# A change to a kernel

A Trainium2 kernel in raw Bass. Each change is traced through the code before it is run; then its result is given, and at the end why.

## The inputs

From the reference program:

~~~python
D_MODEL = 2048
BATCH = 1
SEQ = 256
DEPTH = 1
N_MEM = 256
MLA_HEADS = 16
QK_NOPE_DIM = 128
QK_ROPE_DIM = 64
V_HEAD_DIM = 128
KV_LORA_RANK = 512
QK_HEAD_DIM = QK_NOPE_DIM + QK_ROPE_DIM
SOFTMAX_SCALE = QK_HEAD_DIM ** -0.5
ROPE_THETA = 10000.0
Q_BLOCK = 128
LRU_WIDTH = D_MODEL
LRU_BLOCKS = 16
LRU_BLOCK_DIM = LRU_WIDTH // LRU_BLOCKS
LRU_CONV_WIDTH = 4
LRU_C = 8.0
X_HEADS = 4
X_HEAD_DIM = 128
D_FF = 5632
FFN_CONV_WIDTH = 3
EPS = 1e-6
Q_COLS = MLA_HEADS * QK_HEAD_DIM
IN_SIZES = (Q_COLS, KV_LORA_RANK, QK_ROPE_DIM, LRU_WIDTH, LRU_WIDTH, D_MODEL, D_MODEL)
IN_COLS = sum(IN_SIZES)
IN_SPLIT_IDX = tuple(int(v) for v in np.cumsum(IN_SIZES)[:-1])
kernel_name = "hybrid_mla_rglru_gated_merge_layer"
~~~

The reference program's inputs, by name, type and shape:

~~~text
x: float32 [1, 256, 2048]
mem: float32 [1, 256, 2048]
positions: int32 [1, 256]
g_pre_mix: float32 [1, 2048]
g_post_mix: float32 [1, 2048]
w_in: float32 [1, 2048, 11840]
g_ckv: float32 [1, 512]
w_ukv: float32 [1, 512, 4096]
w_o_mla: float32 [1, 2048, 2048]
w_conv_lru: float32 [1, 4, 2048]
b_conv_lru: float32 [1, 2048]
w_rg: float32 [1, 16, 128, 128]
b_rg: float32 [1, 16, 128]
w_ig: float32 [1, 16, 128, 128]
b_ig: float32 [1, 16, 128]
lru_lambda: float32 [1, 2048]
w_o_lru: float32 [1, 2048, 2048]
w_out: float32 [1, 2048, 2048]
g_pre_x: float32 [1, 2048]
g_post_x: float32 [1, 2048]
g_mem: float32 [1, 2048]
w_cq: float32 [1, 2048, 512]
w_ck: float32 [1, 2048, 512]
w_cv: float32 [1, 2048, 512]
w_co: float32 [1, 512, 2048]
g_pre_ffn: float32 [1, 2048]
g_post_ffn: float32 [1, 2048]
w_up: float32 [1, 2048, 11264]
w_fconv: float32 [1, 3, 11264]
b_fconv: float32 [1, 11264]
w_down: float32 [1, 5632, 2048]
~~~

## The kernel

This version passes the check below. Parts that the changes do not touch are left out, as marked.

~~~python
from contextlib import ExitStack
import concourse.bass as bass
from concourse import mybir
F32 = mybir.dt.float32
F32R = mybir.dt.float32r
I32 = mybir.dt.int32
ALU = mybir.AluOpType
ACT = mybir.ActivationFunctionType
AX = mybir.AxisListType.X
P = 128
D = 2048
T = 256
KT = D // P
# ... lines 14 to 21 left out
EPS = 1e-6
SLOTS = 4
LEAD = 2
OFF_CKV = HEADS * QH
OFF_LX = OFF_CKV + RANK + ROPE
OFF_LY = OFF_LX + D
OFF_GM = OFF_LY + D
OFF_GL = OFF_GM + D
X_BANKS = [5, 6, 7, 1, 2]
# ... lines 31 to 37 stand in the diff
SCALE = QH ** -0.5
TERMS = [(0, 0), (1, 0), (0, 1)]
XSCALE = 128 ** -0.5
Q_ORDER = [1, 2, 0]
NEG = -1e30
G_PRE_MIX, G_POST_MIX, G_PRE_X, G_POST_X, G_MEM, G_PRE_FFN, G_POST_FFN, B_CONV = range(0, 128, 16)
W_CONV, B_RG, B_IG, LAM, G_CKV = 128, 192, 208, 224, 240
W_F, B_F = 256, 640
class Phase:
    def __init__(self, after, trips, ends, crosses=True):
        self.trips, self.ends, self.n = trips, ends, len(ends)
# ... lines 49 to 73 left out
class Tally:
    def __init__(self, eng, sem):
        self.eng, self.sem, self.n, self.off = eng, sem, 0, 0
    def mark(self, ins):
        ins.then_inc(self.sem, 1)
        self.n += 1
        return ins
    def now(self):
        return self.off + self.n
    def wait(self):
        self.eng.wait_ge(self.sem, self.now())
    def link(self, ins):
        self.mark(ins)
        self.wait()
# ... lines 88 to 94 left out
PH_OL = Phase(PH_LRU, 4, [0, 0, 0, 2] * 2, crosses=False)
# ... lines 96 to 98 left out
PH_CV = Phase(PH_CQ, 1, [0, 2, 0, 2])
PH_CO = Phase(PH_CV, 1, [0] * 4)
PH_UP, PH_DN, _last = [], [], PH_CO
# ... lines 102 to 106 left out
def build(nc, a, out):
# ... lines 108 to 117 left out
    with ExitStack() as ctx:
        def sb(name, shape, dt=F32):
            return ctx.enter_context(nc.sbuf_tensor(name, shape, dt))
        def sem(name):
            return ctx.enter_context(nc.semaphore(name))
# ... lines 123 to 125 left out
        asp = sb("asp", [P, KT, 2 * T], F32R)
        big_a = sb("big_a", [P, KT, T])
        big_b = sb("big_b", [P, KT, T])
        scr = sb("scr", [P, 4096])
        cr = sb("cr", [P, 4, T])
        par = sb("par", [P, 6 * P])
        ident = sb("ident", [P, P])
        ones = sb("ones", [P, P])
# ... lines 134 to 138 left out
        nst = sb("nst", [P, 4, 20])
        ps = ctx.enter_context(nc.psum_tensor("ps", [P, 8, 512], F32))
        def s(c, n=1):
            return scr[:, c * T:(c + n) * T]
        a_tok = big_a[:, :, :].rearrange("p (m k) t -> p m (k t)", m=2)
        b_tok = big_b[:, :, :].rearrange("p (m k) t -> p m (k t)", m=2)
# ... lines 145 to 147 left out
        yg = scr[:, :].rearrange("p (m d) -> p m d", m=2)
        PROW = scr[:, 0:6 * P].rearrange("p (t c) -> p t c", c=P)
        GROW = scr[:, 6 * P:7 * P]
        ckv_tok = scr[:, 0:4 * T].rearrange("p (m d) -> p m d", m=2)
# ... lines 152 to 154 left out
        PR = [scr[:, 384 * e:384 * e + 384] for e in range(2)]
        PT = [scr[:, 2048 + 384 * e:2048 + 384 * e + 384] for e in range(2)]
        QRAW, QROPE, ROTT = s(11), s(12), s(13)
        QN = [s(14), s(15)]
        VC = scr[:, 768:1280].rearrange("p (m e d) -> p m e d", m=2, e=2)
        KC = [cur[:, e * T:(e + 1) * T] for e in range(2)]
        GW = cur[:, :].rearrange("p (g e j) -> p g e j", g=2, e=2)
        XR, XC, RG, IG = ([s(n), s(n + 1)] for n in (0, 2, 4, 6))
        TH, SQT, RC, YY = ([s(n), s(n + 1)] for n in (8, 10, 12, 14))
        OLG = [s(0, 2), s(2, 2)]
        CVT = scr[:, 0:4 * T].rearrange("p (m d) -> p m d", m=2)
        CKT = [s(12 + j) for j in range(4)]
        RR = s(11)
# ... lines 168 to 173 stand in the diff
        HID = [s(12), s(13)]
        landed = [sem(f"landed{n}") for n in range(SLOTS)]
        hi_done, lo_done, gemm_step = sem("hi_done"), sem("lo_done"), sem("gemm_step")
        cross_done, tile_out = sem("cross_done"), sem("tile_out")
        dve_self, pool_self = sem("dve_self"), sem("pool_self")
        x_in = [sem(f"x_in{n}") for n in range(8)]
        par_in, pos_in, gate_w_in, mem_in, x2_in = (
            sem(n) for n in ("par_in", "pos_in", "gate_w_in", "mem_in", "x2_in"))
        out_stored = sem("out_stored")
        consts_made, prow_zero, mask_made = sem("consts_made"), sem("prow_zero"), sem("mask_made")
        lam_exp, kv_cur = sem("lam_exp"), sem("kv_cur")
        g_in0, g_turned, g_ready = sem("g_in0"), sem("g_turned"), sem("g_ready")
        par_turned, par_ready = sem("par_turned"), sem("par_ready")
        x_sq, x_scaled, x_turned, x_hi, x_lo = (sem(n) for n in ("x_sq", "x_scaled", "x_turned", "x_hi", "x_lo"))
        ckv_mm, ckv_sq, ckv_out, ckv_scaled, ckv_turned, ckv_hi, ckv_lo = (
            sem(n) for n in ("ckv_mm", "ckv_sq", "ckv_out", "ckv_scaled", "ckv_turned", "ckv_hi", "ckv_lo"))
        var_ready, root_ready = sem("var_ready"), sem("root_ready")
        angle_ready, table_ready = sem("angle_ready"), sem("table_ready")
        rot_done, roped = sem("rot_done"), sem("roped")
        scores_done, neg_max, exps_done, sums_inv, probs_ready, probs_turned, probs_copied, pv_done, o_hi, o_lo = (
            sem(n) for n in ("scores_done", "neg_max", "exps_done", "sums_inv", "probs_ready", "probs_turned",
                             "probs_copied", "pv_done", "o_hi", "o_lo"))
        conv_done, gates_mm, gates_act, lru_t, lru_root, lru_a, lru_scan, y_act, hrg, hrg_hi, hrg_lo = (
            sem(n) for n in ("conv_done", "gates_mm", "gates_act", "lru_t", "lru_root", "lru_a", "lru_scan",
                             "y_act", "hrg", "hrg_hi", "hrg_lo"))
        lru_rc = sem("lru_rc")
        merged_out, m_turned, m_hi, m_lo = sem("merged_out"), sem("m_turned"), sem("m_hi"), sem("m_lo")
        mem_sq, mem_scaled, mem_turned, mem_hi, mem_lo = (
            sem(n) for n in ("mem_sq", "mem_scaled", "mem_turned", "mem_hi", "mem_lo"))
        rms_ready = sem("rms_ready")
        g_mix_in, wo_mm, wo_sq, wo_gain = (sem(n) for n in ("g_mix_in", "wo_mm", "wo_sq", "wo_gain"))
# ... lines 205 to 212 stand in the diff
        fin_sq, fin_out = sem("fin_sq"), sem("fin_out")
        def wo_ready(eng, n):
            if n % 4 == 3:
                eng.wait_ge(gemm_step, PH_WO.g0 + 8 * (n // 4 + 1))
            else:
                eng.wait_ge(wo_mm, 3 * (n // 4) + n % 4 + 1)
        def co_ready(eng, n):
            if n == 7:
                eng.wait_ge(gemm_step, PH_CO.g_end)
            else:
                eng.wait_ge(co_mm, n + 1)
        def wo_cols(n):
            return n // 2 % 2, slice((n // 4) * 1024 + (n % 2) * 512, (n // 4) * 1024 + (n % 2 + 1) * 512)
        def quarter(b):
            return slice(b * 512, (b + 1) * 512)
        def load_x(eng, m):
            for b in range(4):
                eng.dma_start(a_tok[:, m, quarter(b)], x_tok[:, m, quarter(b)]).then_inc(x_in[4 * m + b], 16)
        def load_rows(eng, rows):
            eng.wait_ge(prow_zero, 1)
            for tile, at, name in rows:
                src = a[name]
                if name == "w_fconv":
                    for kk in range(3):
                        eng.dma_start(PROW[0:2 * FT, tile + kk, :], src[0, kk].rearrange("(r c) -> r c", c=P)).then_inc(par_in, 16)
                    continue
                if name == "w_conv_lru":
                    src = src[0].rearrange("k (r c) -> (k r) c", c=P)
                elif name in ("b_rg", "b_ig"):
                    src = src[0]
                else:
                    src = src[0].rearrange("(r c) -> r c", c=P)
                n = src.shape[0]
                eng.dma_start(PROW[at:at + n, tile, :], src).then_inc(par_in, 16)
        def xst(h, n):
            at = 64 + 8 * h + 2 * n
# ... lines 249 to 258 left out
        def rounds(eng, ph, body, first_apart=False, last_apart=False):
            first, n = int(first_apart), ph.trips - last_apart
            if first_apart:
                body(0)
            if n - first == 1:
                body(first)
            else:
                with eng.Fori(first, n) as i:
                    body(i)
            if last_apart:
                body(ph.trips - 1)
        @block.sync
        def _(sp):
# ... lines 272 to 349 left out
            sp.dma_start(g_row, a["g_post_ffn"].to_broadcast([P, D])).then_inc(g_in, 16)
            for m in range(2):
                for b in range(4):
                    sp.wait_ge(fin_out, 4 * m + b + 1)
                    cols = slice(b * 512, (b + 1) * 512)
                    sp.dma_start(out_tok[:, m, cols], out_sb[:, m, cols]).then_inc(out_stored, 16)
            sp.wait_ge(out_stored, 128)
        @block.tensor
        def _(pe):
# ... lines 359 to 371 left out
            def feature_tile(ph, i, c, j, bank, slot, lhs, k0, kn, src, first, last, note):
                for k in range(kn):
                    x = src[:, k0 + k, :]
                    f, l = first and k == 0, last and k == kn - 1
                    parts = [1, 0] if l and not f else [0, 1]
                    for n, part in enumerate(parts):
                        w = T if part else 2 * T
                        mm = pe.matmul(ps[:, bank, 0:w], lhs(part, k), x[:, 0:w], start=(f and part == 0),
# ... lines 380 to 382 left out
            def token_tile(ph, bank, m, rhs, k0, kn, src, first, last, note):
                for k in range(kn):
                    f, l = first and k == 0, last and k == kn - 1
                    parts = [1, 0] if l and not f else [0, 1]
                    for n, part in enumerate(parts):
                        x = src[:, k0 + k, part * T + m * P:part * T + m * P + P]
                        if part:
                            o, r = ps[:, bank, 0:T], rhs(k, False)
                        else:
                            o, r = ps[:, bank, :], rhs(k, True)
                        mm = pe.matmul(o, x, r, start=(f and part == 0), stop=(l and n == 1))
                if note:
# ... lines 395 to 405 stand in the diff
                        ready(8 * h + k)
                    f, l = h == 0 and k == 0, h == 1 and k == 7
                    feature_tile(ph, i, c, 2 * u + j, 2 * u + j, c, lambda part, _, k=k, j=j: wtile(c, part, 8, k, j * P),
                                 8 * h + k, 1, src, f, l, l or (h == 0 and j == 1 and k == 7))
            def wide_unit(ph, i, u, src, between=None, ready=None):
                for c in (2 * u, 2 * u + 1):
                    wide_piece(ph, i, c, src, ready, paced=ready is not None)
                    if between:
                        between(c)
            def rows_mm(bank, src, k, m, c, cols, first, last):
                for t, (part, low) in enumerate(TERMS):
                    mm = pe.matmul(ps[:, bank, :], src[:, k, low * T + m * P:low * T + (m + 1) * P], wsp[:, c, part, cols],
                                   start=(first and t == 0), stop=(last and t == 2))
                return mm
            def token_piece(ph, i, c, src, banks, back=4):
# ... lines 421 to 436 left out
            pe.transpose(ps[:, 4, 0:P], GROW, ident[:, :]).then_inc(g_turned, 1)
# ... lines 438 to 486 left out
            def turn_ckv():
# ... lines 488 to 490 left out
                for j in range(RT):
                    for m in range(2):
                        at = (j % 2) * T + m * P
# ... lines 494 to 613 left out
            for p in range(16):
# ... lines 615 to 619 left out
                pair = (2 * (p % 8), 2 * (p % 8) + 1)
                for m, k in [(m, k) for m in range(2) for k in pair] if p == 0 else [(m, k) for k in pair for m in range(2)]:
                    if p == 0 and k == 0:
                        pe.wait_ge(tile_out, PH_OL.t_end - 2 + 2 * m)
                    for b in range(2):
                        at = (k % 2) * 1024 + b * 512
# ... lines 626 to 648 left out
            for c in range(4):
                wide_piece(PH_CQ, 0, c, hsp, ready=lambda k: pe.wait_ge(x2_lo, k + 1))
# ... lines 651 to 671 left out
            for c in range(4):
                arrive(PH_CV, 0, c)
                u, h = c // 2, c % 2
                for m in range(2):
# ... lines 676 to 680 left out
                    for k in range(8):
                        f, l = h == 0 and k == 0, h == 1 and k == 7
                        token_tile(PH_CV, 2 * u + m, m, lambda _, two, k=k: rhs(k, two), 8 * h + k, 1, asp, f, l,
                                   l or (h == 0 and m == 1 and k == 7))
                if c == 0:
                    for h in range(XH):
                        x_scores(h)
                if c == 1:
                    for h in range(XH):
                        x_turn(h)
# ... lines 691 to 749 stand in the diff
                def dn_mm(c, k, m, b, first, last):
                    return rows_mm(4 * m + b, hsp, k, m, c, quarter(b), first, last)
                if n:
                    pe.wait_ge(y_out, 8 * n)
                for k in range(fn - 4):
                    i, c = k // 4, k % 4
                    arrive(dn, i, c)
                    pe.wait_ge(hid_lo, f0 + k + 1)
                    for m in (1, 0):
                        if k == 0 and m == 0:
                            pe.wait_ge(tile_out, up.t_end)
# ... lines 761 to 763 left out
                i, last_ks = dn.trips - 1, range(fn - 4, fn)
# ... lines 765 to 784 left out
        def _(act):
            load_x(act, 1)
            def root(n, out_, in_, scale=1.0):
                act.wait_ge(var_ready, n)
                act.activation(out_, in_, ACT.Sqrt, scale=scale).then_inc(root_ready, 1)
            def hi(ph, i, c):
                p0 = ph.p0 + c
                if isinstance(i, int) and ph.p(i, c) >= PIECES:
                    return
                if c >= SLOTS and c - SLOTS < ph.n:
                    act.wait_ge(gemm_step, ph.g(i, ph.used[c - SLOTS]))
                elif not isinstance(i, int) or ph.g(i, 0) > 0:
                    act.wait_ge(gemm_step, ph.g(i, 0))
                act.wait_ge(landed[p0 % SLOTS], ph.landed(i, c))
                n = piece_size(ph, c)
                act.activation(wsp[:, p0 % SLOTS, 0, 0:n], raw[:, p0 % SLOTS, 0:n], ACT.Copy).then_inc(hi_done, 1)
            def cross(ph, i, j, slot=None, bank=None, scaled=None):
                slot = j % 4 if slot is None else slot
                bank = j % 4 if bank is None else bank
# ... lines 804 to 815 left out
            for b in range(4):
                for m in range(2):
                    act.wait_ge(x_in[4 * m + b], 16)
                    act.activation(b_tok[:, m, quarter(b)], a_tok[:, m, quarter(b)], ACT.Square,
                                   accum_out=nst[:, 3, 4 * m + b:4 * m + b + 1]).then_inc(x_sq, 1)
# ... lines 821 to 823 left out
            def x_high(ks):
                for k in ks:
                    act.wait_ge(x_turned, k - k % 2 + 2)
                    act.activation(hsp[:, k, 0:T], ps[:, X_BANKS[k // 2 % 5], (k % 2) * T:(k % 2 + 1) * T], ACT.Copy,
                                   scale=par[:, G_PRE_MIX + k:G_PRE_MIX + k + 1]).then_inc(x_hi, 1)
# ... lines 829 to 848 left out
            for j in range(RT):
                act.wait_ge(ckv_turned, j - j % 2 + 2)
                act.activation(asp[:, j, 0:T], ps[:, 5 + j // 2, (j % 2) * T:(j % 2 + 1) * T], ACT.Copy,
                               scale=par[:, G_CKV + j:G_CKV + j + 1]).then_inc(ckv_hi, 1)
# ... lines 853 to 869 left out
            def attention(u, ph, i, between):
# ... lines 871 to 875 left out
                for e in range(2):
                    act.wait_ge(neg_max, u * 2 + e + 1)
                    for q in range(2):
                        n = 2 * e + q
                        blk = PR[e][:, P * q:P * q + P * (q + 1)]
                        act.activation(blk, blk, ACT.Exp, bias=st[:, 12 + n:13 + n],
                                       accum_out=st[:, 16 + n:17 + n]).then_inc(exps_done, 1)
# ... lines 883 to 964 left out
            def o_lru(i):
                first, last = (isinstance(i, int) and i == n for n in (0, PH_OL.trips - 1))
# ... lines 967 to 981 left out
            def mem_high(ks):
                for k in ks:
                    act.wait_ge(mem_turned, k - k % 2 + 2)
                    act.activation(asp[:, k, 0:T], ps[:, 4 + (k // 2) % 4, (k % 2) * T:(k % 2 + 1) * T], ACT.Copy,
                                   scale=par[:, G_MEM + k:G_MEM + k + 1]).then_inc(mem_hi, 1)
            def square(out_, in_, norm, m, b):
                return act.activation(out_, in_, ACT.Square, accum_out=nst[:, norm, 4 * m + b:4 * m + b + 1])
# ... lines 989 to 1010 left out
            def x2_high(ks):
                for k in ks:
                    act.wait_ge(x2_turned, k - k % 2 + 2)
                    act.activation(hsp[:, k, 0:T], ps[:, 4 + (k // 2) % 4, (k % 2) * T:(k % 2 + 1) * T], ACT.Copy,
                                   scale=par[:, G_PRE_X + k:G_PRE_X + k + 1]).then_inc(x2_hi, 1)
            def x2_square(ns):
                for n in ns:
# ... lines 1018 to 1021 left out
                    square(junk[n % 2], a_tok[:, m, quarter(b)], 1, m, b).then_inc(x2_sq, 1)
            for c in range(4):
                hi(PH_CK, 0, c + LEAD)
                if c == 0:
# ... lines 1026 to 1028 left out
                    act.dma_start(g_res, a["g_post_x"].to_broadcast([P, D])).then_inc(g_x_in, 16)
# ... lines 1030 to 1045 left out
            def x_exps(h):
                act.wait_ge(neg_max, HEADS + h + 1)
                for q in range(2):
                    act.activation(XP[h][:, q, :], ps[:, 4 + h, q * T:(q + 1) * T], ACT.Exp,
                                   bias=xst(h, 1)[:, q:q + 1], scale=nst[:, 1, 16 + q:17 + q], accum_out=xst(h, 2)[:, q:q + 1]).then_inc(exps_done, 1)
            def x_copy(h):
                act.wait_ge(probs_turned, HEADS + h + 1)
                act.activation(XP[h], ps[:, 4 + h, :].rearrange("p (m t) -> p m t", m=2), ACT.Copy).then_inc(probs_copied, 1)
            def co_hi(h):
                act.wait_ge(pv_done, HEADS // 2 + h + 1)
                act.activation(hsp[:, h, 0:T], ps[:, 4 + h, 0:T], ACT.Copy).then_inc(o_hi, 1)
            for c in range(4):
                hi(PH_CV, 0, c + LEAD)
# ... lines 1059 to 1065 left out
                        x_copy(h)
            for h in range(2):
                co_hi(h)
            for e in range(2):
                cross(PH_CV, 0, 2 + e)
            hi(PH_CO, 0, 2)
# ... lines 1072 to 1084 stand in the diff
                    if 4 * m + b >= 2:
# ... lines 1086 to 1114 stand in the diff
                    pair(0)
# ... lines 1116 to 1125 stand in the diff
                    for e in range(2):
                        act.wait_ge(up_conv, i * 4 + 2 * f0 + e + 1)
# ... lines 1128 to 1134 stand in the diff
                        act.activation(hsp[:, bass.ds(i * 2 + e, 1), 0:T].rearrange("p a t -> p (a t)"), HID[e],
# ... lines 1136 to 1143 stand in the diff
                def dn_round(i):
                    for c in range(4):
                        hi(dn, i, c + LEAD)
                rounds(act, dn, dn_round, last_apart=(n == len(GROUPS) - 1))
            act.wait_ge(lo_done, PIECES)
            for m in range(2):
                for b in range(4):
                    act.wait_ge(y_out, 8 * (len(GROUPS) - 1) + 4 * m + b + 1)
                    act.activation(sq_junk[:, b * 512:(b + 1) * 512], y_tok[:, m, b * 512:(b + 1) * 512], ACT.Square,
                                   accum_out=st[:, 40 + 4 * m + b:41 + 4 * m + b]).then_inc(fin_sq, 1)
                root(9 + m, st[:, 4 + m:5 + m], st[:, 2 + m:3 + m])
        @block.vector
        def _(dve):
            own = Tally(dve, dve_self)
            def lo(ph, i, c):
                p0 = ph.p0 + c
                if isinstance(i, int) and ph.p(i, c) >= PIECES:
                    return
                dve.wait_ge(hi_done, ph.p(i, c) + 1)
                n, slot = piece_size(ph, c), p0 % SLOTS
                dve.tensor_tensor(wsp[:, slot, 1, 0:n], raw[:, slot, 0:n], wsp[:, slot, 0, 0:n].bitcast(F32),
                                  ALU.subtract).then_inc(lo_done, 1)
            def add(ph, i, j, dst, slot=None, bank=None):
                slot = j % 4 if slot is None else slot
                bank = j % 4 if bank is None else bank
# ... lines 1169 to 1172 left out
            def small_rms(n, src_sem, count):
                dve.wait_ge(src_sem, count)
                dve.tensor_scalar(st[:, 2:4], st[:, 0:2], 1.0 / D, EPS, ALU.mult, ALU.add).then_inc(var_ready, 1)
                dve.wait_ge(root_ready, n)
                newton(st[:, 2:4], st[:, 4:6], st[:, 6:8], st[:, 26:28])
            def newton(v, root_, r0, r):
                own.link(dve.reciprocal(r0, root_))
                own.link(dve.tensor_tensor(r, r0, r0, ALU.mult))
                own.link(dve.tensor_tensor(r, r, v, ALU.mult))
                own.link(dve.tensor_scalar(r, r, -0.5, 1.5, ALU.mult, ALU.add))
                ins = dve.tensor_tensor(r, r, r0, ALU.mult)
                ins.then_inc(rms_ready, 1)
                rms_n[0] += 1
                dve.wait_ge(rms_ready, rms_n[0])
            rms_n = [0]
            def tok_rms(n, norm, ms, sq_sem, count):
                v, root_, r0, r = (nst[:, norm, at + ms.start:at + ms.stop] for at in (8, 10, 12, 14))
                dve.wait_ge(sq_sem, count)
                own.link(dve.tensor_reduce(v, nst[:, norm, 0:8].rearrange("p (m b) -> p m b", m=2)[:, ms, :], AX, ALU.add))
                dve.tensor_scalar(v, v, 1.0 / D, EPS, ALU.mult, ALU.add).then_inc(var_ready, 1)
                dve.wait_ge(root_ready, n)
                newton(v, root_, r0, r)
# ... lines 1195 to 1231 left out
            for to in (0, 64):
                ins = dve.tensor_tensor(KRAW[to:to + 64, :], ps[64:P, 4, 0:T], cr[64:P, 3, :], ALU.add)
# ... lines 1234 to 1264 left out
            def q_out(ph, i):
# ... lines 1266 to 1268 left out
                for n, b in enumerate(Q_ORDER):
                    dve.wait_ge(cross_done, ph.x(i, n) + 1)
                    if b == 0:
                        ins = dve.tensor_tensor(QN[0], ps[:, b, 0:T], cr[:, n, :], ALU.add)
                    else:
                        for src, dst, to in moves[b]:
                            ins = dve.tensor_tensor(dst[to, :], ps[src, b, 0:T], cr[src, n, :], ALU.add)
# ... lines 1276 to 1287 left out
            e_, s_, s2, p_ = st[:, 48:64], st[:, 32:48], st[:, 64:80], st[:, 80:96]
# ... lines 1289 to 1349 left out
            def lru(i):
# ... lines 1351 to 1360 left out
                for d in (1, 2, 3):
                    for e in range(2):
                        dve.wait_ge(dve_self, own.now() - 1 + (e if d == 3 else 0))
                        ins = dve.scalar_tensor_tensor(out=XC[e][:, d:T], in0=XR[e][:, 0:T - d],
# ... lines 1365 to 1398 left out
            def o_lru(i):
                first, last = (isinstance(i, int) and i == n for n in (0, PH_OL.trips - 1))
# ... lines 1401 to 1423 left out
            def wo_gains(ns):
                for n in ns:
                    dve.wait_ge(wo_sq, n + 1)
                    m, cols = wo_cols(n)
                    dve.tensor_tensor(b_tok[:, m, cols], ps[:, n, :], g_res[:, cols], ALU.mult).then_inc(wo_gain, 1)
            def make_diag(norm, m):
                dve.tensor_scalar(diag[m], ident[:, :], nst[:, norm, 14 + m:15 + m], None, ALU.mult).then_inc(diag_made, 1)
# ... lines 1431 to 1468 left out
            for c in range(4):
# ... lines 1470 to 1475 left out
                if c == 2:
                    tok_rms(5, 1, slice(0, 2), x2_sq, 8)
                    dve.tensor_scalar(nst[:, 1, 16:18], nst[:, 1, 14:16], XSCALE, None, ALU.mult).then_inc(x2_scale, 1)
                    dve.tensor_scalar(nst[:, 1, 18:20], nst[:, 1, 14:16], -XSCALE, None, ALU.mult).then_inc(x2_scale, 1)
            def x_max(h):
# ... lines 1481 to 1483 left out
                dve.tensor_tensor(xst(h, 1), xst(h, 0), nst[:, 1, 18:20], ALU.mult).then_inc(neg_max, 1)
# ... lines 1485 to 1490 left out
            def co_lo(h):
                dve.wait_ge(o_hi, HEADS // 2 + h + 1)
                dve.tensor_tensor(hsp[:, h, T:2 * T], ps[:, 4 + h, 0:T], hsp[:, h, 0:T].bitcast(F32), ALU.subtract).then_inc(o_lo, 1)
# ... lines 1494 to 1503 left out
            for h in range(2):
                co_lo(h)
            for e in range(2):
                add(PH_CV, 0, 2 + e, CVT[:, e, T:2 * T]).then_inc(tile_out, 1)
            lo(PH_CO, 0, 2)
# ... lines 1509 to 1547 stand in the diff
                    def unit(v):
                        for e in range(2):
                            dve.wait_ge(tile_out, up.t(i, 2 * v + e) + 1)
                            dve.tensor_tensor(UR[2 * v + e], cr[:, 2 * v + e, :], RR, ALU.mult).then_inc(up_ready, 1)
                        for e in range(2):
                            m = i * 2 + f0 + e + v * FT
                            dve.wait_ge(up_bias, i * 4 + 2 * f0 + 2 * v + e + 1)
                            buf, src = UC[2 * v + e], UR[2 * v + e]
                            own.mark(dve.scalar_tensor_tensor(out=buf[:, 1:T], in0=src[:, 0:T - 1], scalar=col(W_F + P, m),
                                                              in1=buf[:, 1:T], op0=ALU.mult, op1=ALU.add))
                        for e in range(2):
                            m = i * 2 + f0 + e + v * FT
                            dve.wait_ge(dve_self, own.now() - 1 + e)
# ... lines 1561 to 1594 stand in the diff
                        m = hsp[:, bass.ds(i * 2 + e, 1), :].rearrange("p a t -> p (a t)")
                        dve.tensor_tensor(m[:, T:2 * T], HID[e], m[:, 0:T].bitcast(F32), ALU.subtract).then_inc(hid_lo, 1)
                    assert own.n == base[0] + 4
# ... lines 1598 to 1605 stand in the diff
                own.n, own.off = base[0] + 4 * up.trips, 0
                def dn_y(m, b):
                    if n < len(GROUPS) - 1 and (m, b) == (1, 3):
                        dve.wait_ge(gemm_step, dn.g_end)
                    else:
                        dve.wait_ge(dn_done, 7 * n + 4 * m + b + 1)
                    y, src = y_tok[:, m, b * 512:(b + 1) * 512], ps[:, 4 * m + b, :]
                    if n == 0:
                        dve.tensor_copy(y, src).then_inc(y_out, 1)
                    else:
                        dve.tensor_tensor(y, y, src, ALU.add).then_inc(y_out, 1)
                with dve.Fori(0, dn.trips - 1) as i:
                    for c in range(4):
                        lo(dn, i, c + LEAD)
                lo(dn, dn.trips - 1, 2)
                lo(dn, dn.trips - 1, 3)
# ... lines 1622 to 1628 left out
            def gain(m, b):
                cols = slice(b * 512, (b + 1) * 512)
                dve.wait_ge(y_out, 8 * (len(GROUPS) - 1) + 4 * m + b + 1)
                own.mark(dve.tensor_tensor(yg[:, m, cols], y_tok[:, m, cols], g_row[:, cols], ALU.mult))
            def fin_rms(m):
                v, root_, r0, r = (st[:, at + m:at + m + 1] for at in (2, 4, 6, 26))
                dve.wait_ge(fin_sq, 4 * m + 4)
                own.link(dve.tensor_reduce(st[:, 48 + m:49 + m], st[:, 40 + 4 * m:44 + 4 * m], AX, ALU.add))
                dve.tensor_scalar(v, st[:, 48 + m:49 + m], 1.0 / D, EPS, ALU.mult, ALU.add).then_inc(var_ready, 1)
                dve.wait_ge(root_ready, 9 + m)
                newton(v, root_, r0, r)
            def fin(m, b):
                cols = slice(b * 512, (b + 1) * 512)
                dve.scalar_tensor_tensor(out=out_sb[:, m, cols], in0=yg[:, m, cols], scalar=st[:, 26 + m:27 + m],
                                         in1=x3_tok[:, m, cols], op0=ALU.mult, op1=ALU.add).then_inc(fin_out, 1)
# ... lines 1644 to 1660 left out
        def _(pool):
# ... lines 1662 to 1711 left out
            for (f0, fn), up in zip(GROUPS, PH_UP):
                def up_round(i):
                    for e in range(2):
                        done = i * 2 + f0 + e
                        pool.wait_ge(gelu_done, done + 1)
                        pool.wait_ge(up_conv, i * 4 + 2 * f0 + 2 + e + 1)
                        if not isinstance(i, int) or f0:
                            pool.wait_ge(hid_lo, i * 2 + f0)
                        pool.tensor_tensor(HID[e], UC[e], UC[2 + e], ALU.mult).then_inc(hid_out, 1)
# ... lines 1721 to 1739 left out
~~~

## The check

Each version is built for the chip and then run in the instruction-level simulator with its race detector on. The run must end, and the outputs must be finite and agree with the reference within bounds. A version can fail by a data race, a semaphore race, a deadlock, NaN or inf, wrong values, a read of memory that it has not written, or a refusal by the build. The simulator fills memory that was never written with NaN and refuses most reads of bytes that still belong to an earlier tile.

## Change 1, to the kernel above

~~~diff
--- before.py
+++ after.py
@@ -31,7 +31,7 @@
 X_LATER = [(4, 5), (6, 7, 8, 9), (10, 11, 12, 13, 14, 15)]
 X2_TURNS = [range(0), range(8), range(8, 12), range(12, 16)]
 X2_EVICTS = [range(0), range(0), range(8), range(8, 12)]
-X3_BANKS = [[(0, 0, 4), (1, 4, 4), (2, 8, 4), (3, 12, 4)], [(4, 0, 2), (5, 2, 2), (6, 4, 3), (7, 7, 3), (2, 10, 3), (3, 13, 3)]]
+X3_BANKS = [2, 3, 4, 5, 6, 7, 2, 3]
 TWO_PI = (6.28125, 0.0019350051879882812, 3.019916050561733e-07)
 MAGIC = 12582912.0
 PI = 3.141592653589793
@@ -168,6 +168,7 @@
         g_res = scr[:, 4 * T:12 * T]
         junk, junk3 = ([scr[:, n * T:(n + 2) * T] for n in at] for at in ((0, 2), (12, 14)))
         diag = [mask[:, m * P:(m + 1) * P] for m in range(2)]
+        x3_junk = scr[:, 0:2048]
         CQ = [big_b[:, j, :] for j in range(XH)]
         XP = [big_b[:, n:n + 2, :] for n in (4, 6, 8, 10)]
         UR, UC = [s(0), s(1), s(4), s(5)], [s(2), s(3), s(6), s(7)]
@@ -205,8 +206,8 @@
         x2_out, x2_sq, x2_scale, x2_turned, x2_hi, x2_lo = (
             sem(n) for n in ("x2_out", "x2_sq", "x2_scale", "x2_turned", "x2_hi", "x2_lo"))
         g_x_in, co_mm, co_sq, co_gain, diag_made = (sem(n) for n in ("g_x_in", "co_mm", "co_sq", "co_gain", "diag_made"))
-        x3_turned, x3_hi, x3_lo, x3_out, x3_sq, rr_mm = (
-            sem(n) for n in ("x3_turned", "x3_hi", "x3_lo", "x3_out", "x3_sq", "rr_mm"))
+        x3_turned, x3_hi, x3_lo, x3_sq, rr_mm = (sem(n) for n in ("x3_turned", "x3_hi", "x3_lo", "x3_sq", "rr_mm"))
+        x3_out = [sem(f"x3_out{m}") for m in range(2)]
         up_ready, up_bias, up_conv, gelu_done, hid_out, hid_hi, hid_lo = (
             sem(n) for n in ("up_ready", "up_bias", "up_conv", "gelu_done", "hid_out", "hid_hi", "hid_lo"))
         dn_done, y_out, g_in = sem("dn_done"), sem("y_out"), sem("g_in")
@@ -395,11 +396,13 @@
                     mm.then_inc(gemm_step, 1)
             def wtile(slot, part, kn, k, c0, cn=P):
                 return wsp[:, slot, part, 0:2048 // kn * kn].rearrange("p (k c) -> p k c", k=kn)[:, k, c0:c0 + cn]
-            def wide_piece(ph, i, c, src, ready=None, paced=False):
+            def wide_piece(ph, i, c, src, ready=None, paced=False, halfway=None):
                 u, h = c // 2, c % 2
                 arrive(ph, i, c)
                 order = [(j, k) for k in range(8) for j in range(2)] if paced else [(j, k) for j in range(2) for k in range(8)]
                 for j, k in order:
+                    if halfway and j == 1 and k == 0:
+                        halfway()
                     if k == 0 and h == 0:
                         claim(ph, i, 2 * u + j)
                     if ready and j == 0:
@@ -691,59 +694,69 @@
                 if c == 2:
                     for h in range(2):
                         x_pv(h)
-            def co(c, m):
+            def co(c, m, bs=range(4)):
                 arrive(PH_CO, 0, c)
                 pe.wait_ge(o_lo, HEADS // 2 + (XH if m else c + 1))
-                for b in range(4):
-                    if c == 0 and m == 0 and b % 2 == 0:
+                for b in bs:
+                    if (c, m) == (0, 0) and b % 2 == 0:
                         pe.wait_ge(tile_out, PH_CV.t_end - 2 + b)
                     mm = rows_mm(4 * m + b, hsp, c, m, c, quarter(b), c == 0, c == 3)
                     if c == 3 and (m, b) != (1, 3):
                         mm.then_inc(co_mm, 1)
-                if m:
+                if m and bs[-1] == 3:
                     mm.then_inc(gemm_step, 1)
-            def turn_x3(m):
-                pe.wait_ge(diag_made, m + 1)
-                if m:
-                    pe.wait_ge(x3_lo, KT)
-                for bank, k0, kn in X3_BANKS[m]:
-                    for k in range(k0, k0 + kn):
-                        cols = slice(k * P, (k + 1) * P)
-                        o = ps[:, bank, (k - k0) * P:(k - k0 + 1) * P]
-                        pe.matmul(o, a_tok[:, m, cols], ident[:, :], start=True, stop=False)
-                        mm = pe.matmul(o, b_tok[:, m, cols], diag[m], start=False, stop=True)
-                    mm.then_inc(x3_turned, 1)
+            def turn_x3(m, ks):
+                for k in ks:
+                    if k % 4 == 0:
+                        pe.wait_ge(x3_out[m], k // 4 + 1)
+                    if k == 4:
+                        pe.wait_ge(co_gain, 8)
+                        pe.wait_ge(co_sq, 8)
+                    if k == 12:
+                        pe.wait_ge(x3_lo, 4)
+                    at = (k % 2) * T + m * P
+                    mm = pe.transpose(ps[:, X3_BANKS[k // 2], at:at + P], a_tok[:, m, k * P:(k + 1) * P], ident[:, :])
+                    if m:
+                        mm.then_inc(x3_turned, 1)
+            def keep_warm(count):
+                for _ in range(count):
+                    pe.matmul(ps[:, 1, 0:P], ident[:, :], ident[:, :], start=True, stop=True)
             co(0, 0)
             x_pv(2)
             x_pv(3)
-            for c in range(1, 4):
-                co(c, 0)
-            for c in range(3):
-                co(c, 1)
-            turn_x3(0)
-            co(3, 1)
-            turn_x3(1)
+            co(1, 0)
+            co(0, 1)
+            co(1, 1)
+            for m in range(2):
+                for b in range(4):
+                    for c in (2, 3):
+                        co(c, m, [b])
+            turn_x3(0, range(4))
+            keep_warm(2)
+            turn_x3(0, range(4, 8))
+            keep_warm(5)
+            turn_x3(1, range(8))
             for n, ((f0, fn), up, dn) in enumerate(zip(GROUPS, PH_UP, PH_DN)):
                 enter(up, [0, 1, 2, 3])
                 if n:
                     pe.wait_ge(y_out, 8 * n - 4)
-                def up_round(i, first=False, second=False):
+                def up_round(i, first=False):
                     def x3_ready(k):
-                        pe.wait_ge(x3_lo, KT + k + 1)
-                    def rr_sum(c):
-                        if c == 0:
-                            pe.wait_ge(diag_made, 4)
+                        if k in (3, 7):
                             for m in range(2):
-                                mm = pe.matmul(ps[:, 4, m * P:(m + 1) * P], ones[:, :], diag[m], start=True, stop=True)
-                            mm.then_inc(rr_mm, 1)
-                    wide_unit(up, i, 0, asp, between=rr_sum if second else None, ready=x3_ready if first else None)
-                    if first:
-                        pe.wait_ge(x3_lo, 2 * KT)
-                    wide_unit(up, i, 1, asp)
+                                turn_x3(m, range(k + 5, k + 9))
+                        pe.wait_ge(x3_lo, k + 1)
+                    def rr_sum():
+                        pe.wait_ge(diag_made, 2)
+                        for m in range(2):
+                            mm = pe.matmul(ps[:, 4, m * P:(m + 1) * P], ones[:, :], diag[m], start=True, stop=True)
+                        mm.then_inc(rr_mm, 1)
+                    wide_unit(up, i, 0, asp, ready=x3_ready if first else None)
+                    wide_piece(up, i, 2, asp)
+                    wide_piece(up, i, 3, asp, halfway=rr_sum if first else None)
                 if n == 0:
                     up_round(0, first=True)
-                    up_round(1, second=True)
-                    with pe.Fori(2, up.trips) as i:
+                    with pe.Fori(1, up.trips) as i:
                         up_round(i)
                 else:
                     rounds(pe, up, up_round)
@@ -1072,13 +1085,20 @@
             for h in range(2, XH):
                 co_hi(h)
             hi(PH_CO, 0, 3)
-            def x3_high(m, groups):
-                for n in groups:
-                    bank, k0, kn = X3_BANKS[m][n]
-                    act.wait_ge(x3_turned, 4 * m + n + 1)
-                    for k in range(k0, k0 + kn):
-                        act.activation(asp[:, k, m * P:(m + 1) * P], ps[:, bank, (k - k0) * P:(k - k0 + 1) * P], ACT.Copy,
-                                       scale=par[:, G_PRE_FFN + k:G_PRE_FFN + k + 1]).then_inc(x3_hi, 1)
+            def x3_high(ks):
+                for k in ks:
+                    act.wait_ge(x3_turned, k - k % 2 + 2)
+                    act.activation(asp[:, k, 0:T], ps[:, X3_BANKS[k // 2], (k % 2) * T:(k % 2 + 1) * T], ACT.Copy,
+                                   scale=par[:, G_PRE_FFN + k:G_PRE_FFN + k + 1]).then_inc(x3_hi, 1)
+            def x3_square(m):
+                act.wait_ge(x3_out[m], 4)
+                if m:
+                    act.wait_ge(x3_sq, 1)
+                else:
+                    act.wait_ge(co_gain, 8)
+                act.activation(x3_junk, a_tok[:, m, :], ACT.Square, accum_out=nst[:, 3, 8 + m:9 + m]).then_inc(x3_sq, 1)
+            hi(PH_CO, 0, 4)
+            hi(PH_CO, 0, 5)
             for m in range(2):
                 for b in range(4):
                     co_ready(act, 4 * m + b)
@@ -1086,29 +1106,23 @@
                         act.wait_ge(co_sq, 4 * m + b - 1)
                     square(junk3[b % 2], ps[:, 4 * m + b, :], 2, m, b).then_inc(co_sq, 1)
                 root2(6 + m, 2, slice(m, m + 1))
-                if m == 0:
-                    hi(PH_CO, 0, 4)
-                    x3_high(0, range(4))
-            x3_high(1, range(4))
-            hi(PH_CO, 0, 5)
-            x3_high(1, range(4, 6))
+            x3_high(range(12))
+            hi(PH_UP[0], 0, 2)
+            x3_high(range(12, KT))
+            x3_square(0)
+            hi(PH_UP[0], 0, 3)
+            x3_square(1)
             for n, ((f0, fn), up, dn) in enumerate(zip(GROUPS, PH_UP, PH_DN)):
-                def up_round(i, first=False, split=False):
+                def up_round(i, first=False):
                     def bias(v):
                         for e in range(2):
                             act.wait_ge(up_ready, i * 4 + 2 * f0 + 2 * v + e + 1)
                             m = i * 2 + f0 + e + v * FT
                             act.activation(UC[2 * v + e], UR[2 * v + e], ACT.Identity, scale=col(W_F + 2 * P, m),
                                            bias=col(B_F, m)).then_inc(up_bias, 1)
-                    if not split:
+                    if not first:
                         for c in (2, 3):
                             hi(up, i, c)
-                            if first:
-                                for b in range(4):
-                                    act.wait_ge(x3_out, 4 * (c - 2) + b + 1)
-                                    if 4 * (c - 2) + b >= 2:
-                                        act.wait_ge(x3_sq, 4 * (c - 2) + b - 1)
-                                    square(junk3[b % 2], a_tok[:, c - 2, quarter(b)], 3, c - 2, b).then_inc(x3_sq, 1)
                     def pair(v):
                         for j in (2 * v, 2 * v + 1):
                             cross(up, i, j, scaled=None if first else i * 4 + 2 * f0 + j - 3)
@@ -1116,10 +1130,7 @@
                     if first:
                         root2(8, 3, slice(0, 2))
                         hi(up, i, 4)
-                        pair(1)
                         hi(up, i, 5)
-                        hi(up, i, 6)
-                        hi(up, i, 7)
                     bias(0)
                     if not first:
                         hi(up, i, 4)
@@ -1128,7 +1139,7 @@
                         act.activation(UC[e], UC[e], ACT.Gelu_apprx_tanh).then_inc(gelu_done, 1)
                     if not first:
                         hi(up, i, 5)
-                        pair(1)
+                    pair(1)
                     bias(1)
                     for e in range(2):
                         act.wait_ge(hid_out, i * 2 + f0 + e + 1)
@@ -1136,8 +1147,7 @@
                                        ACT.Copy).then_inc(hid_hi, 1)
                 if n == 0:
                     up_round(0, first=True)
-                    up_round(1, split=True)
-                    with act.Fori(2, up.trips) as i:
+                    with act.Fori(1, up.trips) as i:
                         up_round(i)
                 else:
                     rounds(act, up, up_round)
@@ -1509,39 +1519,55 @@
             for h in range(2, XH):
                 co_lo(h)
             lo(PH_CO, 0, 3)
-            def co_gains(m):
-                for b in range(4):
+            def co_gains(m, bs):
+                for b in bs:
                     dve.wait_ge(co_sq, 4 * m + b + 1)
                     dve.tensor_tensor(b_tok[:, m, quarter(b)], ps[:, 4 * m + b, :], g_res[:, quarter(b)],
                                       ALU.mult).then_inc(co_gain, 1)
-            def x3_low(m, groups):
-                for n in groups:
-                    bank, k0, kn = X3_BANKS[m][n]
-                    dve.wait_ge(x3_hi, KT * m + k0 + kn)
-                    for k in range(k0, k0 + kn):
-                        dve.scalar_tensor_tensor(out=asp[:, k, T + m * P:T + (m + 1) * P], in0=ps[:, bank, (k - k0) * P:(k - k0 + 1) * P],
-                                                 scalar=par[:, G_PRE_FFN + k:G_PRE_FFN + k + 1],
-                                                 in1=asp[:, k, m * P:(m + 1) * P].bitcast(F32),
-                                                 op0=ALU.mult, op1=ALU.subtract).then_inc(x3_lo, 1)
-            def x3_add(m):
-                for b in range(4):
-                    x = a_tok[:, m, quarter(b)]
-                    dve.scalar_tensor_tensor(out=x, in0=b_tok[:, m, quarter(b)], scalar=nst[:, 2, 14 + m:15 + m], in1=x,
-                                             op0=ALU.mult, op1=ALU.add).then_inc(x3_out, 1)
+            def x3_low(ks):
+                for k in ks:
+                    dve.wait_ge(x3_hi, k - k % 2 + 2)
+                    dve.scalar_tensor_tensor(out=asp[:, k, T:2 * T], in0=ps[:, X3_BANKS[k // 2], (k % 2) * T:(k % 2 + 1) * T],
+                                             scalar=par[:, G_PRE_FFN + k:G_PRE_FFN + k + 1], in1=asp[:, k, 0:T].bitcast(F32),
+                                             op0=ALU.mult, op1=ALU.subtract).then_inc(x3_lo, 1)
+            def x3_add(m, b):
+                x = a_tok[:, m, quarter(b)]
+                dve.scalar_tensor_tensor(out=x, in0=b_tok[:, m, quarter(b)], scalar=nst[:, 2, 14 + m:15 + m], in1=x,
+                                         op0=ALU.mult, op1=ALU.add).then_inc(x3_out[m], 1)
+            def co_norm(m):
+                v, root_, r0, r, vh, s_ = (nst[:, 2, at + m:at + m + 1] for at in (8, 10, 12, 14, 16, 18))
+                dve.wait_ge(co_sq, 4 * m + 4)
+                own.link(dve.tensor_reduce(s_, nst[:, 2, 4 * m:4 * m + 4], AX, ALU.add))
+                dve.tensor_scalar(v, s_, 1.0 / D, EPS, ALU.mult, ALU.add).then_inc(var_ready, 1)
+                own.mark(dve.tensor_scalar(vh, s_, -0.5 / D, -0.5 * EPS, ALU.mult, ALU.add))
+                co_gains(m, [3])
+                dve.wait_ge(root_ready, 6 + m)
+                own.link(dve.reciprocal(r0, root_))
+                own.link(dve.scalar_tensor_tensor(out=r, in0=r0, scalar=vh, in1=r0, op0=ALU.mult, op1=ALU.mult))
+                dve.scalar_tensor_tensor(out=r, in0=r, scalar=1.5, in1=r0, op0=ALU.add, op1=ALU.mult).then_inc(rms_ready, 1)
+                rms_n[0] += 1
+                dve.wait_ge(rms_ready, rms_n[0])
+            lo(PH_CO, 0, 4)
+            lo(PH_CO, 0, 5)
             dve.wait_ge(g_x_in, 16)
-            for m in range(2):
-                co_gains(m)
-                tok_rms(6 + m, 2, slice(m, m + 1), co_sq, 4 * m + 4)
-                make_diag(2, m)
-                if m == 0:
-                    lo(PH_CO, 0, 4)
-                    x3_low(0, range(4))
-            x3_low(1, range(4))
-            lo(PH_CO, 0, 5)
-            x3_low(1, range(4, 6))
+            co_gains(0, range(3))
+            co_norm(0)
+            x3_add(0, 0)
+            x3_add(0, 1)
+            co_gains(1, range(3))
+            co_norm(1)
+            x3_add(1, 0)
+            x3_add(1, 1)
+            x3_low(range(4))
+            x3_add(0, 2)
+            x3_add(1, 2)
+            x3_low(range(4, 8))
+            x3_add(0, 3)
+            x3_add(1, 3)
+            x3_low(range(8, KT))
             for n, ((f0, fn), up, dn) in enumerate(zip(GROUPS, PH_UP, PH_DN)):
                 n0 = own.n
-                def up_round(i, first=False, split=False):
+                def up_round(i, first=False):
                     def sums(v):
                         for j in (2 * v, 2 * v + 1):
                             add(up, i, j, cr[:, j, :]).then_inc(tile_out, 1)
@@ -1561,34 +1587,29 @@
                             buf, src = UC[2 * v + e], UR[2 * v + e]
                             dve.scalar_tensor_tensor(out=buf[:, 2:T], in0=src[:, 0:T - 2], scalar=col(W_F, m),
                                                      in1=buf[:, 2:T], op0=ALU.mult, op1=ALU.add).then_inc(up_conv, 1)
+                    lo(up, i, 2)
+                    lo(up, i, 3)
                     if first:
-                        for m in range(2):
-                            lo(up, i, 2 + m)
-                            x3_add(m)
-                        sums(0)
-                        tok_rms(8, 3, slice(0, 2), x3_sq, 8)
+                        v = nst[:, 3, 8:10]
+                        dve.wait_ge(x3_sq, 2)
+                        dve.tensor_scalar(v, v, 1.0 / D, EPS, ALU.mult, ALU.add).then_inc(var_ready, 1)
+                    sums(0)
+                    if first:
+                        dve.wait_ge(root_ready, 8)
+                        newton(v, nst[:, 3, 10:12], nst[:, 3, 12:14], nst[:, 3, 14:16])
                         for m in range(2):
                             make_diag(3, m)
-                        lo(up, i, 4)
-                        sums(1)
-                        lo(up, i, 5)
                         dve.wait_ge(rr_mm, 1)
                         own.link(dve.tensor_copy(RR, ps[:, 4, 0:T]))
                         base[0] = own.n
-                    own.n, own.off = base[0], i * 4
-                    if not first and not split:
-                        lo(up, i, 2)
-                        lo(up, i, 3)
-                    if not first:
-                        sums(0)
-                    unit(0)
-                    if first:
-                        lo(up, i, 6)
-                        lo(up, i, 7)
-                    else:
                         lo(up, i, 4)
                         lo(up, i, 5)
-                        sums(1)
+                    own.n, own.off = base[0], i * 4
+                    unit(0)
+                    if not first:
+                        lo(up, i, 4)
+                        lo(up, i, 5)
+                    sums(1)
                     unit(1)
                     for e in range(2):
                         dve.wait_ge(hid_hi, i * 2 + f0 + e + 1)
@@ -1598,8 +1619,7 @@
                 base = [own.n]
                 if n == 0:
                     up_round(0, first=True)
-                    up_round(1, split=True)
-                    with dve.Fori(2, up.trips) as i:
+                    with dve.Fori(1, up.trips) as i:
                         up_round(i)
                 else:
                     rounds(dve, up, up_round)
~~~

### Trace

1. Hunks in order.
 - X3_BANKS becomes [2,3,4,5,6,7,2,3], indexed by k//2. x3_junk = scr[:, 0:2048] is new.
 - x3_out becomes two semaphores.
 - PE: wide_piece gains `halfway`; co takes `bs`; turn_x3 is a plain transpose of a_tok; keep_warm writes bank 1; CO order changes; the up phase loses its "second" trip; rr_sum moves to trip 0.
 - ACT: x3_high works per k on T columns; x3_square replaces the quarter squares; the hi calls move; pair(1) is unconditional in one place.
 - DVE: co_norm, x3_add(m, b) and x3_low(ks) are new; x3_add writes before the turns; trip 0 forms RR before unit(0); Fori starts at 1.

2. CO steps. `if m and bs[-1] == 3` increments gemm_step at co(0,1), co(1,1), then at (m,b)=(1,3) for c=2 and c=3: four, in piece order, as [0]*4 has four pieces. co_mm fires at c=3 for seven (m,b) in order 0..6, and co_ready(7) takes g_end. Each bank starts only at c=0 and stops at c=3. Does hi(PH_CO,0,4) overwrite slot 0 while it is in use? It waits for the step of piece 0, carried by co(0,1), which now follows co(0,0) and is piece 0's last use. Piece 1 is likewise finished at co(1,1). Those two need o_lo for all heads, which DVE issues before lo(PH_CO,0,4), so no cycle forms.

3. Banks 4..7 under co(0,1): these held the heads' outputs. The wait is `HEADS // 2 + XH` on o_lo, so both ACT's and DVE's reads of banks 4+h have ended. Banks 0..3 keep the tile_out waits for (0,0).

4. co_norm on nst[:,2]: for m=0 the columns are v 8, root 10, r0 12, r 14, vh 16, s_ 18; for m=1 each plus one, highest 19 of 20. s_ is linked before use. vh is marked without a wait; the later `own.link(dve.reciprocal(r0, root_))` waits for a count that includes vh's mark. The arithmetic is (r0·(−v/2))·r0, then (r+1.5)·r0: the Newton step. var_ready goes to 6 and 7, then 8 in trip 0; root_ready 6, 7, 8 match, and fin keeps 9 and 10.

5. Is x3_add(0,0) reading b_tok stale? The Trainium skill warns that a Vector read after a Vector write needs a semaphore. After co_gains(0,[3]) come two linked instructions and a wait on rms_ready, all later on the same engine than every gain of that m. For m=1 the same chain stands before x3_add(1,0). The scalar column 14+m is covered by the rms_ready wait. g_res is read only after g_x_in reaches 16.

6. turn_x3 by hand. m=0, k=0..3: waits x3_out[0] ≥ 1, writes banks 2,3 at columns 0 and 256. x3_add(0,0) follows co_norm(0), which waited co_sq 4 and made gain 3, so neither ACT nor DVE reads banks 0..3 any longer. keep_warm's bank 1 is free by the same chain. k=4: waits x3_out[0] ≥ 2, co_gain 8 and co_sq 8, so banks 4..7 are free. m=1 writes columns 128 and 384 and increments x3_turned to 8. Trip 0, k=3: k=8..11 go to banks 6,7 after x3_out[m] ≥ 3. k=7: k=12..15 go to banks 2,3 after x3_out[m] ≥ 4 and x3_lo ≥ 4, meaning DVE has read k=0..3 out of those banks, and ACT before it. x3_turned ends at 16.

7. Do ACT and DVE meet in a bank? x3_high(0) waits x3_turned 2, both slices of bank 2; x3_low(0) waits x3_hi 2, so ACT has left bank 2. The last pair waits 16 and 16. PE is past each bank then, both m halves being written before m=1's increment.

8. Is there a cycle? PE at k=3 needs x3_out[m]=3; DVE gives it after x3_low(0..3), needing x3_hi 4 and x3_turned 4, already 8 by then. PE at k=7 needs x3_out=4, after x3_low(4..7), needing turned 8. x3_low(8..15) needs turns 8..15, and PE's waits until then ask for at most x3_lo 8. ACT's hi(PH_UP[0],0,2) stands after x3_high(11) and needs gemm_step past CO, which precedes the turns. It closes.

9. Banks 2,3 are also unit 1's accumulators. wide_piece c=1 makes x3_ready(15) wait x3_lo ≥ 16 before its last k, so piece 2 starts after all x3_low reads. Unit 0 accumulates in banks 0,1, and a transpose in 6,7,2,3 clears bits only in its own bank, by the skill's PSUM page on the zero region. Does keep_warm spoil bank 1? Unit 0 restarts that bank with first_mm.

10. x3_junk covers g_res columns 1024..2047; x3_square(0) waits co_gain 8. CVT lies at 0..1023, read by x_pv, earlier on PE than the co_mm that ACT already waited for. x3_square(1) waits x3_sq 1 before rewriting the junk. UR and UC also lie in 0..2047: DVE waits x3_sq 2 before unit(0), and bias follows up_ready. RR, columns 2816..3071, comes after all gains on DVE, with many waits between. a_tok is read by x3_square only after x3_out[m] 4.

11. Trip 0 tail. DVE: lo 2, lo 3, x3_sq 2, var_ready 8, sums(0), root_ready 8, newton, diag ×2, rr_mm. ACT: pair(0), root2(8), hi 4, hi 5, bias(0). PE: piece 3, j=1, waits diag_made 2, needing only pieces 0 and 1 and ACT's root. rr_sum writes bank 4, whose last read was x3_low(5). diag_made starts at 0 because the old turn waited m+1, and make_diag now runs only for norm 3. lo 4 and lo 5 follow rr_mm; hi 4 and 5 need pieces 0 and 1 done.

12. Piece order is the same on both engines: UP 0,1 (as CO 4,5), 2,3, 4,5; then trip 1 does 2..5. hi(up,0,2) and hi(up,0,3) reuse slots whose CO pieces ended by the g(0,0) wait. In trip 1, `scaled` for j is 4+j−3 = j+1, the up_ready count of cr[:, j] in trip 0. base[0] is reset after the links, four marks follow per trip, off = 4i; the last trip ends at base[0] + 4·trips.

13. The bodies of claim, enter and root2 are left out, as are the lines that load g_row; no shown name conflicts with them. The new operands are fp32 transposes into PSUM and ACT/DVE forms with one PSUM input.

14. Riskiest is the reuse of banks 2,3 for k=12..15 amid readers and before unit 1; the x3_lo ≥ 4 and x3_lo ≥ 16 waits close it. No fault has been found, so the forecast is that the check passes.

Verdict before the run: it passes the check (chance of passing: 83 in 100).

### Result

The version passed the check. It also gave the right result on a Trainium2 chip.

## Why change 1 passed

A near version failed with a data race:

~~~text
RaceCondition: Single-core race (core 0)
READ(asp) without proper synchronization with prior op WRITE(asp) which is Activation instruction #640, but this READ is only synchronized with Activation instructions through #639.
Prior Instruction I-7521 : ACT Activation wait:S[x3_turned]>=2 out=[dt.float32r@asp_set:[[8192, 128], [1, 256]]] in=[dt.float32@ps_set+1024:[[4096, 128], [1, 256]], 0, dt.float32@par_set+80:[[768, 128], [1, 1]], 0] func=ActivationFunctionType.Copy  update:S[x3_hi]++1
[cut]
~~~

From that version to this one:

~~~diff
--- before.py
+++ after.py
@@ -755,5 +755,10 @@
                     wide_piece(up, i, 2, asp)
                     wide_piece(up, i, 3, asp, halfway=rr_sum if first else None)
-                rounds(pe, up, up_round, first_apart=(n == 0))
+                if n == 0:
+                    up_round(0, first=True)
+                    with pe.Fori(1, up.trips) as i:
+                        up_round(i)
+                else:
+                    rounds(pe, up, up_round)
                 def dn_mm(c, k, m, b, first, last):
                     return rows_mm(4 * m + b, hsp, k, m, c, quarter(b), first, last)
~~~

The easiest place to break is the first FFN trip on PE. `asp` is still being rewritten by `x3_high` and `x3_low` when unit 0 starts to read it, and the transposes of k=8 to 15, sixteen with both m, are issued inside that unit. Only `up_round(0, first=True)` turns on `ready=x3_ready` and `halfway=rr_sum`. With it, PE waits `x3_lo` ≥ k+1 before the matmuls of k. DVE's `x3_low` for k waits `x3_hi`, so ACT's half of `asp` is covered too.

The near version called `rounds(pe, up, up_round, first_apart=(n == 0))`. Its `body(0)` peels trip 0 but leaves `first=False`, so no `x3_lo` wait precedes the reads. The message fits. The unordered write is ACT #640, waiting `x3_turned` ≥ 2, reading `ps_set+1024` (bank 2 at 512 columns a bank) into the first 256 columns of `asp`: `x3_high` for k=0. The reader is unnamed, likely the first unit 0 matmul.

That version would also have lacked the transposes of k=8 to 15 and the `rr_mm` increment that DVE waits for; a hang from that was not run.

The deciding rule comes from the code and the message: a read on another engine needs a semaphore wait covering the write. The Trainium skill's architecture page likewise has engines synchronise only through semaphores.

The trace in hindsight. No step of the synchronisation argument is false. Step 13 is wrong that the lines that load `g_row` are left out: `sp.dma_start(g_row, a["g_post_ffn"].to_broadcast([P, D])).then_inc(g_in, 16)` is printed, and only the definition of `g_row` and the lines before the load are left out. Step 10's "g_res columns 1024..2047" are columns of `scr`; counted within `g_res` they are 0 to 1023, and the wait on `co_gain` 8 covers them all the same. Steps 6 to 9 decided it: the transposes' waits, the hand-over from ACT to DVE in each bank, and `x3_ready(15)` before unit 1 takes banks 2 and 3. They take it for granted that trip 0 runs with `first` set. The trace never quoted `up_round(0, first=True)` or tested the read of `asp` at k=0, which is where the near version failed. Step 13 names the bodies of `claim`, `enter` and `root2` as left out. The step 4 count of `var_ready` also leans on left-out lines that increment it earlier, and the slot waits of steps 2 and 12 lean on the left-out methods of `Phase`. The pass settles these doubts for the simulator, and the stated chip run gave the right result.

To carry over. When a loop's first trip is peeled and its synchronisation hangs on a flag such as `first`, check that the peeled call really passes the flag on every engine: peeling alone adds no wait.
